# A change to a kernel

A Trainium2 kernel in Tile. Each change is traced through the code before it is run; then its result is given, and at the end why.

## The inputs

From the reference program:

~~~python
D_MODEL = 1024
BATCH = 1
SEQ = 256
DEPTH = 2
CHUNK = 64
MEM_LEN = 256
HEAD_GROUP = 64
A_WIDTH = 384
B_WIDTH = 320
C_WIDTH = 320
MIX_WIDTH = A_WIDTH + B_WIDTH + C_WIDTH
N_MIX_GROUPS = MIX_WIDTH // HEAD_GROUP
C_GROUPS = C_WIDTH // HEAD_GROUP
A_KERNEL = 31
B_KERNEL = 3
GMLP_BLOCK = 128
PROJ_WIDTH = 2 * A_WIDTH + 3 * B_WIDTH + 2 * C_WIDTH
X_HEADS = 4
X_HEAD_DIM = D_MODEL // X_HEADS
D_FF = 2816
N_EXPERTS = 8
TOP_K = 2
D_EXPERT = 3584
N_DENSE = (DEPTH + 1) // 2
N_MOE = DEPTH // 2
EPS = 1e-6
kernel_name = "hybrid_conv_gmlp_moe_encoder"
_drawn_inputs = setup_inputs
def setup_inputs(seed: int = 0) -> dict:
    key = jax.random.key(seed)
    ks = jax.random.split(key, 32)
    f32 = jnp.float32
    def nrm(k, shape, scale):
        return jax.random.normal(k, shape, f32) * scale
    def gain(k, shape):
        return 1.0 + 0.02 * jax.random.normal(k, shape, f32)
    return {
        "x": nrm(ks[0], (BATCH, SEQ, D_MODEL), 1.0),
        "mem": nrm(ks[1], (BATCH, MEM_LEN, D_MODEL), 1.0),
        "norm_mix_g": gain(ks[2], (DEPTH, D_MODEL)),
        "w_in": nrm(ks[3], (DEPTH, D_MODEL, PROJ_WIDTH), D_MODEL ** -0.5),
        "conv_a_w": nrm(ks[4], (DEPTH, A_KERNEL, A_WIDTH), A_KERNEL ** -0.5),
        "conv_a_b": nrm(ks[5], (DEPTH, A_WIDTH), 0.02),
        "ln_a_g": gain(ks[6], (DEPTH, A_WIDTH)),
        "ln_a_b": nrm(ks[7], (DEPTH, A_WIDTH), 0.02),
        "conv_b_w": nrm(ks[8], (DEPTH, B_KERNEL, B_WIDTH), B_KERNEL ** -0.5),
        "ln_c_g": gain(ks[9], (DEPTH, C_WIDTH)),
        "ln_c_b": nrm(ks[10], (DEPTH, C_WIDTH), 0.02),
        "gmlp_ws": nrm(ks[11], (DEPTH, C_GROUPS, GMLP_BLOCK, GMLP_BLOCK), GMLP_BLOCK ** -0.5),
        "gmlp_b": 1.0 + nrm(ks[12], (DEPTH, C_GROUPS, GMLP_BLOCK), 0.1),
        "mix_out_g": gain(ks[13], (DEPTH, MIX_WIDTH)),
        "w_mix_out": nrm(ks[14], (DEPTH, MIX_WIDTH, D_MODEL), MIX_WIDTH ** -0.5),
        "norm_x_g": gain(ks[15], (DEPTH, D_MODEL)),
        "norm_mem_g": gain(ks[16], (DEPTH, D_MODEL)),
        "w_xq": nrm(ks[17], (DEPTH, D_MODEL, D_MODEL), D_MODEL ** -0.5),
        "w_xkv": nrm(ks[18], (DEPTH, D_MODEL, 2 * D_MODEL), D_MODEL ** -0.5),
        "w_xo": nrm(ks[19], (DEPTH, D_MODEL, D_MODEL), D_MODEL ** -0.5),
        "norm_ffn_g": gain(ks[20], (DEPTH, D_MODEL)),
        "ffn_w_gate": nrm(ks[21], (N_DENSE, D_MODEL, D_FF), D_MODEL ** -0.5),
        "ffn_w_up": nrm(ks[22], (N_DENSE, D_MODEL, D_FF), D_MODEL ** -0.5),
        "ffn_w_down": nrm(ks[23], (N_DENSE, D_FF, D_MODEL), D_FF ** -0.5),
        "moe_router": nrm(ks[24], (N_MOE, D_MODEL, N_EXPERTS), D_MODEL ** -0.5),
        "moe_w_gate": nrm(ks[25], (N_MOE, N_EXPERTS, D_MODEL, D_EXPERT), D_MODEL ** -0.5),
        "moe_w_up": nrm(ks[26], (N_MOE, N_EXPERTS, D_MODEL, D_EXPERT), D_MODEL ** -0.5),
        "moe_w_down": nrm(ks[27], (N_MOE, N_EXPERTS, D_EXPERT, D_MODEL), D_EXPERT ** -0.5),
        "norm_final_g": gain(ks[28], (D_MODEL,)),
    }
def setup_inputs(seed=0):
    import zlib
    import numpy as np
    out = dict(_drawn_inputs(seed))
    spreads = {}
    factors = {'ln_c_g': 3.771,
     'ln_c_b': 3.247,
     'norm_x_g': 8.0,
     'norm_mem_g': 3.846,
     'norm_final_g': 7.483,
     'norm_ffn_g': 3.169}
    for name, (base, spread) in spreads.items():
        noise = np.random.default_rng([zlib.crc32(name.encode()), seed]).standard_normal(out[name].shape)
        drawn = base * np.exp(spread * noise) if base else spread * noise
        out[name] = __import__('jax').numpy.asarray(drawn.astype(out[name].dtype))
    for name, factor in factors.items():
        out[name] = (out[name] * factor).astype(out[name].dtype)
    return out
~~~

## The kernel

This version passes the check below. Parts that the changes do not touch are left out, as marked.

~~~python
import contextlib
import numpy as np
import concourse.bass as bass
from concourse import mybir
F32 = mybir.dt.float32
F32R = mybir.dt.float32r
BF16 = mybir.dt.bfloat16
I32 = mybir.dt.int32
AF = mybir.ActivationFunctionType
OP = mybir.AluOpType
AX = mybir.AxisListType
P = 128
D = 1024
S = 256
NT = S // P
KC = D // P
AW, BW, CW = 384, 320, 320
AK, BK = 31, 3
HEADS = 4
FF = 2816
NE = 8
FE = 3584
EPS = 1e-6
RSQRT_SEED = 1597463007.0
C_MIX, C_X, C_MEM, C_FFN, C_OUT = 0, 8, 16, 24, 32
C_AW, C_AB, C_BW, C_GB = 40, 133, 136, 145
NCC = 150
KORD = [6, 7, 4, 5, 3, 0, 1, 2]
ORDER = ["6 b s k a k 6 k m g 9 k r k k t x 8 k 8 k v1000 v",
         "6 b s k a k 6 k m g 9 k r k k t 8 k v1000 v"]
TAPS = [(3, 3, 2), (3, 3, 2)]
SPL = [(j * 512, min(512, FF - j * 512)) for j in range((FF + 511) // 512)]
R_BUFS = 18
M_BUFS = 5
SPLIT_BUFS = 5
SPLIT_AHEAD = 3
SMALL_BUFS = 24
def trunk(tc, x, mem, wa, wb, wc, wl0, wk1, wl1, wff, wmoe, cc, tk, moec, ident_d, gfin, out):
    nc = tc.nc
    PE, ACT, DVE = nc.tensor, nc.scalar, nc.vector
    with contextlib.ExitStack() as c:
        c.enter_context(tc.manual_schedule())
        cp = c.enter_context(tc.tile_pool(name="cp", bufs=1))
        rp = c.enter_context(tc.tile_pool(name="rp", bufs=R_BUFS))
        mp = c.enter_context(tc.tile_pool(name="mp", bufs=M_BUFS))
        hp = c.enter_context(tc.tile_pool(name="hp", bufs=SPLIT_BUFS))
        sp = c.enter_context(tc.tile_pool(name="sp", bufs=SMALL_BUFS))
        pp = c.enter_context(tc.tile_pool(name="pp", bufs=8, space=bass.MemoryType.PSUM))
        n_ = [0]
        def nm(s):
            n_[0] += 1
            return f"{s}{n_[0]}"
        def R(shape, dt=F32, s="r"):
            return rp.tile(shape, dt, name=nm(s), tag="r")
        def M(shape, dt=F32, s="m"):
            return mp.tile(shape, dt, name=nm(s), tag="m")
        def T(shape, dt=F32):
            return sp.tile(shape, dt, name=nm("t"), tag="t")
        def mm(s="mm"):
            return pp.tile([P, 512], F32, name=nm(s), tag="mm")
        h = [cp.tile([P, D], F32, name=f"h{t}") for t in range(NT)]
        ident = cp.tile([P, P], F32, name="ident")
        cct = cp.tile([P, 2 * NCC], F32, name="cct")
        warm = sp.tile([P, 1], F32, name="warm", tag="t")
        nc.gpsimd.memset(warm, 0.0)
        def table(f):
            ACT.activation(warm, warm, f)
# ... lines 68 to 72 left out
        def col(l, i, n=1):
            return cct[:, l * NCC + i:l * NCC + i + n]
        bg = []
        def pop(n):
            while n and bg:
                q = bg.pop(0)
                q.pop(0)()
                if q:
                    bg.append(q)
                n -= 1
        class Stream:
            def __init__(self, srcs, ahead):
                self.src = srcs
                self.parts = [(i, j, w, f) for i, (_, n, w, f) in enumerate(srcs) for j in range(n)]
                self.ahead = ahead
                self.raw, self.split, self.nd, self.ns, self.i = {}, {}, 0, 0, 0
            def dma(self, upto):
                while self.nd < min(upto, len(self.src)):
                    a, n, w, _ = self.src[self.nd]
                    r = R([P, n * w], s="w")
                    if self.nd:
                        nc.sync.dma_start(out=r, in_=a)
                    else:
                        for j in range(n):
                            nc.sync.dma_start(out=r[:, j * w:(j + 1) * w], in_=a[:, j * w:(j + 1) * w])
                    self.raw[self.nd] = r
                    self.nd += 1
            def do_split(self):
# ... lines 101 to 108 left out
                hi = hp.tile([P, w], F32R, name=nm("hi"), tag="hi")
                lo = hp.tile([P, w], F32R, name=nm("lo"), tag="lo")
# ... lines 111 to 114 left out
                self.dma(c + self.ahead)
            def get(self, held=0):
                i = self.i
                while self.ns < min(i + 1 + SPLIT_AHEAD, i - held + SPLIT_BUFS, len(self.parts)):
                    self.do_split()
                self.i += 1
                return self.split.pop(i)
            def many(self, n):
                return [self.get(held=j) for j in range(n)]
        def mm3(ps, ah, al, bh, bl, start, stop):
            PE.matmul(ps, ah, bh, start=start, stop=False)
            PE.matmul(ps, ah, bl, start=False, stop=False)
            PE.matmul(ps, al, bh, start=False, stop=stop)
        def tok(t):
            return slice(t * P, (t + 1) * P)
        def rsqrt(v, n):
# ... lines 131 to 146 left out
        class Rms:
            def __init__(self, src):
                self.src = src
                self.ss = T([P, NT, 2])
            def sq(self, t, n):
                src = self.src[t][:, n * 512:(n + 1) * 512]
                ACT.activation(M([P, 512], BF16, s="jk"), src, AF.Square, accum_out=self.ss[:, t, n:n + 1])
            def r(self):
                v = T([P, NT])
                DVE.tensor_tensor(v, self.ss[:, :, 0], self.ss[:, :, 1], op=OP.add)
                DVE.tensor_scalar(v, v, 1.0 / D, EPS, op0=OP.mult, op1=OP.add)
                return rsqrt(v, NT)
            def all(self):
                for t in range(NT):
                    for n in range(2):
                        self.sq(t, n)
                return self.r()
        def evict_hl(hi, lo, ps):
            ACT.activation(hi, ps, AF.Copy)
            DVE.tensor_tensor(lo, ps, hi.bitcast(F32), op=OP.subtract)
        def evict_bank(items):
            for hi, lo, ps, g in items:
                ACT.activation(hi, ps, AF.Copy, scale=g)
            for hi, lo, ps, g in items:
                DVE.scalar_tensor_tensor(lo, ps, g, hi.bitcast(F32), op0=OP.mult, op1=OP.subtract)
        class XT:
            def __init__(self, s="xt"):
                self.t = [R([P, 2, 4, S], F32R, s=s) for _ in range(2)]
            def hi(self, k, sl=slice(None)):
                return self.t[k // 4][:, 0, k % 4, sl]
            def lo(self, k, sl=slice(None)):
                return self.t[k // 4][:, 1, k % 4, sl]
        def transpose_in(xt, xs, l, gcol, ks):
            for k0 in range(0, len(ks), 2):
                kk = ks[k0:k0 + 2]
                ps = mm().rearrange("p (k s) -> p k s", k=2)
                for j, k in enumerate(kk):
                    for t in range(NT):
                        PE.transpose(ps[:, j, tok(t)], xs[:, t, k * P:(k + 1) * P], ident)
                evict_bank([(xt.hi(k), xt.lo(k), ps[:, j, :], col(l, gcol + k)) for j, k in enumerate(kk)])
        class Norm:
            def __init__(self, l, gcol, split=True):
                self.l, self.g, self.split = l, gcol, split
                self.xt = XT() if split else None
                self.xf = None if split else R([P, KC, S], s="xf")
                self.rms = Rms(h)
            def T(self, t, k0s=(0, 4)):
                for k0 in k0s:
                    ps = mm()
                    for j in range(4):
                        k = k0 + j
                        PE.transpose(ps[:, j * P:(j + 1) * P], h[t][:, k * P:(k + 1) * P], ident)
                    src = [(k0 + j, ps[:, j * P:(j + 1) * P], col(self.l, self.g + k0 + j)) for j in range(4)]
                    if self.split:
                        evict_bank([(self.xt.hi(k, tok(t)), self.xt.lo(k, tok(t)), p_, g) for k, p_, g in src])
                    else:
                        for k, p_, g in src:
                            if k0:
                                ev = lambda k=k, p_=p_, g=g: DVE.tensor_scalar(
                                    self.xf[:, k, tok(t)], p_, g, None, op0=OP.mult)
                                if t:
                                    bg.append([ev])
                                else:
                                    ev()
                            else:
                                ACT.activation(self.xf[:, k, tok(t)], p_, AF.Copy, scale=g)
            def stats(self):
                self.rms.sq(1, 1)
                self.r = self.rms.r()
        def proj_cm(st, xt, ps):
            wh, wl = st.get()
            for k in range(KC):
                w = slice(k * P, (k + 1) * P)
                mm3(ps, wh[:, w], wl[:, w], xt.hi(k), xt.lo(k), k == 0, k == KC - 1)
        def residual(accs, t, n):
            w = slice(n * 512, (n + 1) * 512)
            DVE.tensor_tensor(h[t][:, w], accs[t][n], h[t][:, w], op=OP.add)
        def out_parts(parts, ks, accs, src, first, last, nxt):
            for t in range(NT):
                for n in range(2):
# ... lines 227 to 237 left out
        def banks():
            return [[mm("acc") for _ in range(2)] for _ in range(NT)]
        def project_out(st, order, src, nxt, hook):
            accs = banks()
            for i, k in enumerate(order[:-3]):
                hook(i)
                out_parts([st.get()], [k], accs, src, i == 0, False, None)
            hook(KC - 3)
            out_parts(st.many(3), order[-3:], accs, src, False, True, nxt)
        class KV:
            def __init__(self, l):
                self.l = l
                self.k = [None, None]
                self.v = [None, None]
                self.nk = 0
                self.nv = 0
            def load(self):
                self.m = R([P, NT, D], s="mem")
                nc.sync.dma_start(out=self.m, in_=mem.rearrange("(t p) d -> p t d", p=P))
            def rows(self):
                return [self.m[:, t, :] for t in range(NT)]
            def stats(self):
                self.r = Rms(self.rows()).all()
            def scale(self):
                for t, m in enumerate(self.rows()):
                    ACT.activation(m, m, AF.Copy, scale=self.r[:, t:t + 1])
            def prep(self):
                self.mt = R([P, KC, S], s="mt")
                for b in range(KC // 2):
                    ps = mm().rearrange("p (k s) -> p k s", k=2)
                    for j in range(2):
                        for t in range(NT):
                            k = 2 * b + j
                            PE.transpose(ps[:, j, tok(t)], self.m[:, t, k * P:(k + 1) * P], ident)
                    for j in range(2):
                        k = 2 * b + j
                        ACT.activation(self.mt[:, k, :], ps[:, j, :], AF.Copy, scale=col(self.l, C_MEM + k))
# ... lines 275 to 289 left out
            def split_m(self, halves=(0, 1)):
                if halves[0] == 0:
                    self.ms = XT("ms")
                for i in halves:
                    t = self.ms.t[i]
                    src = self.mt[:, 4 * i:4 * i + 4, :]
                    ACT.activation(t[:, 0], src, AF.Copy)
                    DVE.tensor_tensor(t[:, 1], src, t[:, 0].bitcast(F32), op=OP.subtract)
# ... lines 298 to 314 left out
            def kh(self, hd, d, i):
                return self.k[hd // 2][:, i, hd % 2, d, :]
            def vh(self, hd, m, d, i):
                return self.v[hd // 2][:, i, hd % 2, m, d * P:(d + 1) * P]
# ... lines 319 to 333 left out
        def mixer(l, st, kv, norm, start):
# ... lines 335 to 339 left out
            def load_tk():
                nc.sync.dma_start(out=tkt, in_=tk[l])
                nc.gpsimd.memset(wst[64:128, :, 0:64], 0.0)
# ... lines 343 to 348 left out
            nc.gpsimd.memset(ga[:, :, 0:pa], 0.0)
            nc.gpsimd.memset(gb[:, :, 0:pb], 0.0)
            start()
            def rr(t):
                return norm.r[:, t:t + 1]
            def tap(dst, src, k, n, wc, bc=None):
                w = col(l, wc + k)[0:n]
                if k:
                    return lambda: DVE.scalar_tensor_tensor(dst, src[:, k:k + S], w, dst, op0=OP.mult, op1=OP.add)
                if bc is None:
                    return lambda: ACT.activation(dst, src[:, 0:S], AF.Copy, scale=w)
                return lambda: ACT.activation(dst, src[:, 0:S], AF.Identity, scale=w, bias=col(l, bc)[0:n])
            def a_block(i, hooks):
                z = token_group(st, xt, 1, 2 * P, 4, TAPS[l][0], hooks)
                g = M([P, NT, P], s="g")
                sg = M([P, NT, P], s="sg")
                for t in range(NT):
                    ACT.activation(sg[:, t, :], z[t][0][:, P:], AF.Sigmoid, scale=rr(t))
                for t in range(NT):
                    DVE.scalar_tensor_tensor(g[:, t, :], z[t][0][:, 0:P], rr(t), sg[:, t, :],
                                             op0=OP.mult, op1=OP.mult)
                def channels():
                    ps = mm()
                    for t in range(NT):
                        PE.transpose(ps[:, tok(t)], g[:, t, :], ident)
                    ACT.activation(ga[:, i, pa:], ps[:, 0:S], AF.Copy)
                    bg.append([tap(ca[:, i, :], ga[:, i, :], k, P, C_AW + i * AK, C_AB + i) for k in range(AK)])
                return channels
            todo = []
            for i in range(3):
                if todo:
                    hook = {0: todo.pop()}
                else:
                    hook = {}
                if i == 1:
                    hook[1] = load_tk
                todo.append(a_block(i, hook))
            hook = {0: todo.pop()}
            if l == 0:
                hook.update({2: kv.stats, 4: kv.scale})
            zb = token_group(st, xt, 3, BW, 1, TAPS[l][1], hook)
            y = R([P, NT, D], s="y")
            pr = []
            for t in range(NT):
                cg, p_, b_ = M([P, BW], s="cg"), M([P, BW], s="pr"), y[:, t, AW:AW + BW]
                ACT.activation(cg, zb[t][1], AF.Copy, scale=rr(t))
                DVE.scalar_tensor_tensor(p_, zb[t][2], rr(t), cg, op0=OP.mult, op1=OP.mult)
                ACT.activation(b_, zb[t][0], AF.Copy, scale=rr(t))
                pr.append(p_)
            def b_channels():
                for i, n in enumerate((P, P, 64)):
                    ps = mm()
                    for t in range(NT):
                        PE.transpose(ps[0:n, tok(t)], pr[t][:, i * P:i * P + n], ident)
                    ACT.activation(gb[0:n, i, pb:], ps[0:n, 0:S], AF.Copy)
                    bg.insert(0, [tap(cb[0:n, i, :], gb[0:n, i, :], k, n, C_BW + i * BK) for k in range(BK)])
            zc = token_group(st, xt, 2, CW, 1, TAPS[l][2], {1: b_channels, 4: kv.prep} if l == 0 else {1: b_channels})
            cv = []
            for t in range(NT):
                v, u = M([P, CW], s="cv"), y[:, t, AW + BW:]
                ACT.activation(v, zc[t][1], AF.Gelu_apprx_tanh, scale=rr(t))
                ACT.activation(u, zc[t][0], AF.Gelu_apprx_tanh, scale=rr(t))
                cv.append(v)
            table(AF.Silu)
            def ln(dst, src, g, b, on_dve):
                def stats():
                    mv = T([P, NT, 2])
                    for t in range(NT):
                        bs = T([P, 6])
                        DVE.bn_stats(bs, src[t])
                        DVE.bn_aggr(mv[:, t, :], bs)
                    v = T([P, NT])
# ... lines 421 to 424 left out
                    for t in range(NT):
                        if t < on_dve:
                            DVE.tensor_scalar(dst[t], src[t], mv[:, t, 0:1], r[:, t:t + 1],
                                              op0=OP.subtract, op1=OP.mult)
                        else:
                            ACT.activation(dst[t], src[t], AF.Identity, scale=r[:, t:t + 1], bias=nb[:, t:t + 1])
                def affine(t):
                    DVE.tensor_tensor(dst[t], dst[t], g, op=OP.mult)
                    DVE.tensor_tensor(dst[t], dst[t], b, op=OP.add)
                return stats, affine
            def group_rms(c0, n, on_act):
# ... lines 436 to 438 left out
                def squares(g0=0, g1=ng):
                    for t in range(NT):
                        q = M([P, (g1 - g0) * 64], s="sq")
                        sq.append(q)
                        if on_act:
                            for g in range(g0, g1):
                                w = slice((g - g0) * 64, (g - g0 + 1) * 64)
                                ACT.activation(q[:, w], y[:, t, c0 + g * 64:c0 + (g + 1) * 64], AF.Square,
                                               accum_out=ss[:, t * ng + g:t * ng + g + 1])
                        else:
                            ACT.activation(q, y[:, t, c0:c0 + n], AF.Square)
                def scale():
                    if not on_act:
                        for t in range(NT):
                            DVE.tensor_reduce(ss[:, t * ng:(t + 1) * ng], sq[t].rearrange("p (g c) -> p g c", c=64),
                                              axis=AX.X, op=OP.add)
                    v = T([P, NT * ng])
                    DVE.tensor_scalar(v, ss, 1.0 / 64, EPS, op0=OP.mult, op1=OP.add)
                    r = rsqrt(v, NT * ng)
                    for t in range(NT):
                        yv = y[:, t, c0:c0 + n].rearrange("p (g c) -> p g c", c=64)
                        DVE.tensor_tensor(yv, yv, r[:, t * ng:(t + 1) * ng].unsqueeze(2).to_broadcast([P, ng, 64]),
                                          op=OP.mult)
                return squares, scale
            sq_bc, sc_bc = group_rms(AW, BW + CW, True)
            sq_a, sc_a = group_rms(0, AW, False)
            def b_back():
                for t in range(NT):
                    ps = mm()
                    for i, n in enumerate((P, P, 64)):
                        PE.transpose(ps[:, i * P:i * P + n], cb[0:n, i, tok(t)], ident[0:n, 0:n])
                    b = y[:, t, AW:AW + BW]
                    DVE.tensor_tensor(b, ps[:, 0:BW], b, op=OP.mult)
                sq_bc(0, 5)
            cm = []
            def c_mix():
                for t in range(NT):
                    ps = mm()
                    for g in range(5):
                        w = slice(g * 64, (g + 1) * 64)
                        PE.matmul(ps[:, w], wst[:, g, :], cv[t][:, w], start=True, stop=True)
                    m = M([P, CW], s="mx")
                    for g in range(5):
                        w = slice(g * 64, (g + 1) * 64)
                        ACT.activation(m[:, w], ps[:, w], AF.Identity, bias=col(l, C_GB + g))
                    cm.append(m)
            def c_gate():
                for t in range(NT):
                    u = y[:, t, AW + BW:]
                    DVE.tensor_tensor(u, cm[t], u, op=OP.mult)
                sq_bc(5, 10)
            yt = XT()
            st_c, af_c = ln(cv, cv, lncg, lncb, 0)
            def affine_c():
                for t in range(NT):
                    af_c(t)
# ... lines 495 to 497 left out
            for w in ORDER[l].split():
                if w.isdigit():
                    pop(int(w))
                elif w[0] == "v":
                    kv.v_head(st, (lambda: pop(int(w[1:]))) if w[1:] else None)
                else:
                    acts[w]()
            pop(1000)
            aps = []
            for t in range(NT):
                ps = mm()
                for i in range(3):
                    PE.transpose(ps[:, i * P:(i + 1) * P], ca[:, i, tok(t)], ident)
                aps.append(ps[:, 0:AW])
            ya = [y[:, t, 0:AW] for t in range(NT)]
            st_a, af_a = ln(ya, aps, lnag, lnab, 1)
# ... lines 514 to 521 left out
            def hook(i):
                if i == 1:
                    sc_a()
                if i == 4:
                    transpose_in(yt, y, l, C_OUT, KORD[5:8])
            project_out(st, KORD, lambda k, t: (yt.hi(k, tok(t)), yt.lo(k, tok(t))), nxt, hook)
            return nxt
        def attention(l, st, kv, norm, nxt):
# ... lines 530 to 536 left out
            def qproj(hd):
                ps = mm().rearrange("p (d s) -> p d s", d=2)
                for d in range(2):
                    proj_cm(st, xt, ps[:, d, :])
                q[hd] = [M([P, 2, S], F32R, s="q") for _ in range(2)]
                evict_hl(q[hd][0], q[hd][1], ps)
            def scores(hd):
                ps = mm().rearrange("p (t s) -> p t s", t=2)
                qh, ql = q.pop(hd)
                for t in range(NT):
                    for d in range(2):
                        mm3(ps[:, t, :], qh[:, d, tok(t)], ql[:, d, tok(t)],
                            kv.kh(hd, d, 0), kv.kh(hd, d, 1), d == 0, d == 1)
                mx = T([P, NT])
# ... lines 551 to 555 left out
                for t in range(NT):
                    ACT.activation(e[:, t, :], ps[:, t, :], AF.Exp, bias=nb[:, t:t + 1], scale=r16[:, t:t + 1],
                                   accum_out=sm[:, t:t + 1])
                rs = T([P, NT])
# ... lines 560 to 563 left out
            def p_transpose(hd):
                ps = mm().rearrange("p (m s) -> p m s", m=2)
                e = p.pop(hd)
                for m in range(NT):
                    for t in range(NT):
                        PE.transpose(ps[:, m, tok(t)], e[:, t, m * P:(m + 1) * P], ident)
                pt[hd] = [M([P, NT, S], F32R, s="pt") for _ in range(2)]
                evict_hl(pt[hd][0], pt[hd][1], ps)
            def values(hd):
                ps = mm().rearrange("p (d s) -> p d s", d=2)
                ph, pl = pt.pop(hd)
                for d in range(2):
                    for m in range(NT):
                        mm3(ps[:, d, :], kv.vh(hd, m, d, 0), kv.vh(hd, m, d, 1),
                            ph[:, m, :], pl[:, m, :], m == 0, m == NT - 1)
                if hd % 2 == 0:
                    o[hd // 2] = R([P, 2, 2, 2, S], F32R, s="o")
                t = o[hd // 2]
                evict_hl(t[:, 0, hd % 2], t[:, 1, hd % 2], ps)
            def osrc(k, t):
                hd, d = k // 2, k % 2
                return tuple(o[hd // 2][:, i, hd % 2, d, tok(t)] for i in range(2))
            qproj(0)
            qproj(1)
# ... lines 588 to 597 left out
            def hook(i):
                if i == 2:
                    p_transpose(2)
                    p_transpose(3)
                if i == 3:
                    values(2)
                if i == 4:
                    values(3)
            project_out(st, list(range(KC)), osrc, nxt, hook)
        later = []
        def pe_later(n=1):
            for _ in range(n):
                if later:
                    later.pop(0)()
        class Step:
            ahead = before = mid = r = nxt = half = done = None
        def up(st, s, accs, mid=None):
            np_ = s.w // 128
            per = 1024 // s.w
            def part(i, wh, wl, t):
                for j in range(per):
                    k = i * per + j
                    w = slice(j * s.w, (j + 1) * s.w)
                    a, b = s.x(k, t)
                    mm3(accs[t][:, 0:s.w], a, b, wh[:, w], wl[:, w], k == 0, k == KC - 1)
            if mid and s.nt > 1:
                parts = st.many(np_)
                for t in range(s.nt):
                    for i in range(np_):
                        part(i, *parts[i], t)
                        if t == 0 and i == np_ // 2 - 1:
                            mid()
            else:
                for i in range(np_):
                    w = st.get()
                    for t in range(s.nt):
                        part(i, *w, t)
                    if mid and i == 1:
                        mid()
        def act_T(s):
# ... lines 638 to 640 left out
            for t in range(s.nt):
                ps = mm()
                for f in range(s.w // P):
                    PE.transpose(ps[:, f * P:(f + 1) * P], s.a[t][:, f * P:(f + 1) * P], ident)
                if s.nt > 1:
                    ah, al = both[:, t, 0], both[:, t, 1]
                else:
                    ah, al = M([P, 512], F32R, s="ah"), M([P, 512], F32R, s="al")
                evict_hl(ah[:, 0:s.w], al[:, 0:s.w], ps[:, 0:s.w])
                s.ah.append(ah)
                s.al.append(al)
        def down(st, s, hook=None):
            nf = s.w // P
            if s.first:
                s.box["acc"] = [[mm("acc") for _ in range(2)] for _ in range(s.nt)]
            accs = s.box["acc"]
            def src(f, t):
                fs = slice(f * P, (f + 1) * P)
                return s.ah[t][:, fs], s.al[t][:, fs]
            if s.nxt:
                out_parts(st.many(nf), list(range(nf)), accs, src, False, True, s.nxt)
                return
            def part(f, t, n, wh, wl):
                w = slice(n * 512, (n + 1) * 512)
                mm3(accs[t][n], *src(f, t), wh[:, w], wl[:, w], s.first and f == 0, s.last and f == nf - 1)
            for f in range(nf):
                w = st.get()
                for t in range(s.nt):
                    for n in range(2):
                        part(f, t, n, *w)
                        if s.half and f == nf - 1:
                            s.half(n, accs[t][n])
                if f == nf // 2 - 1 and hook:
                    hook()
            if s.done:
                s.done()
        def swiglu(st, steps):
            prev = None
            for s in steps:
                if s.before:
                    s.before()
                if s.ahead:
                    st.ahead = s.ahead
                g = [mm() for _ in range(s.nt)]
                up(st, s, g, s.mid)
                s.a = []
                for t in range(s.nt):
                    a = M([P, 512], s="a")
                    ACT.activation(a[:, 0:s.w], g[t][:, 0:s.w], AF.Silu, scale=s.r(t) if s.r else 1.0)
                    s.a.append(a)
                pe_later()
                if prev:
                    act_T(prev)
                pe_later()
                u = [mm() for _ in range(s.nt)]
                up(st, s, u)
                for t in range(s.nt):
                    a, b = s.a[t][:, 0:s.w], u[t][:, 0:s.w]
                    if s.r:
                        DVE.scalar_tensor_tensor(a, b, s.r(t), a, op0=OP.mult, op1=OP.mult)
                    else:
                        DVE.tensor_tensor(a, b, a, op=OP.mult)
                pe_later()
                if prev:
                    down(st, prev, None if s is not steps[-1] else lambda: act_T(s))
                pe_later()
                prev = s
            down(st, prev)
            pe_later(1000)
        def dense_ffn(st, norm, nxt, before):
            box = {}
            steps = []
            def first_mid():
                norm.T(1)
                table(AF.Silu)
                norm.stats()
            for i, (c0, w) in enumerate(SPL):
                s = Step()
                s.w, s.nt, s.box = w, NT, box
                s.x = lambda k, t: (norm.xt.hi(k, tok(t)), norm.xt.lo(k, tok(t)))
                s.r = lambda t: norm.r[:, t:t + 1]
                s.first, s.last = i == 0, i == len(SPL) - 1
                if i == 0:
                    s.mid = first_mid
                s.before = before.get(i)
                if s.last:
                    s.nxt = nxt
                steps.append(s)
            swiglu(st, steps)
        mct = cp.tile([P, 256], F32, name="mct")
        iota = mct[:, 128:256]
        tri = cp.tile([P, 2, P], BF16, name="tri")
        def load_moe():
            f = M([P, P], s="tri")
            nc.sync.dma_start(out=mct, in_=moec[:, 0:256])
            nc.sync.dma_start(out=f, in_=moec[:, 256:384])
            nc.gpsimd.tensor_copy(tri[:, 0, :], f)
            nc.gpsimd.memset(tri[:, 1, :], 1.0)
        def route(norm):
            rt = mct[:, 0:64].rearrange("p (k e) -> p k e", e=NE)
            earlier = mct[:, 64:128].rearrange("p (e f) -> p e f", f=NE)
            ps = mm()
            lp = ps[:, 0:NT * NE].rearrange("p (t e) -> p t e", t=NT)
            def logits(t, ks):
                for k in ks:
                    PE.matmul(lp[:, t, :], norm.xf[:, k, tok(t)], rt[:, k, :], start=k == 0, stop=k == KC - 1)
            norm.rms.sq(1, 1)
            norm.T(1, (0,))
            logits(0, range(4))
            norm.T(1, (4,))
            r = norm.rms.r()
            pop(1000)
            logits(0, range(4, KC))
            logits(1, range(KC))
            xn = R([P, NT, D], s="xn")
            for t in range(NT):
                ACT.activation(xn[:, t, :], h[t], AF.Copy, scale=r[:, t:t + 1])
            lg, rank = T([P, NT, NE]), T([P, NT, NE])
            DVE.tensor_copy(lg, lp)
            a, b = M([P, NT, NE, NE], s="rk"), M([P, NT, NE, NE], s="rk")
            other = lg.unsqueeze(2).to_broadcast([P, NT, NE, NE])
            mine = lg.unsqueeze(3).to_broadcast([P, NT, NE, NE])
            DVE.tensor_tensor(a, other, mine, op=OP.is_gt)
            DVE.tensor_tensor(b, other, mine, op=OP.is_equal)
            DVE.tensor_tensor(b, b, earlier.unsqueeze(1).to_broadcast([P, NT, NE, NE]), op=OP.mult)
            DVE.tensor_tensor(a, a, b, op=OP.add)
            DVE.tensor_reduce(rank, a, axis=AX.X, op=OP.add)
            one, two, sel = T([P, NT, NE]), T([P, NT, NE]), T([P, NT, NE])
            selb = T([P, NT, NE], BF16)
            DVE.tensor_scalar(selb, rank, 1.5, None, op0=OP.is_lt)
            DVE.tensor_scalar(sel, rank, 1.5, None, op0=OP.is_lt)
            pc = mm()
            pos = pc[:, 0:NT * NE].rearrange("p (t e) -> p t e", t=NT)
            cnt = pc[:, 32:32 + NE]
            PE.matmul(pos[:, 0, :], tri[:, 0, :], selb[:, 0, :], start=True, stop=True)
            PE.matmul(pos[:, 1, :], tri[:, 1, :], selb[:, 0, :], start=True, stop=False)
            PE.matmul(pos[:, 1, :], tri[:, 0, :], selb[:, 1, :], start=False, stop=True)
            PE.matmul(cnt, tri[:, 1, :], selb[:, 0, :], start=True, stop=False)
            PE.matmul(cnt, tri[:, 1, :], selb[:, 1, :], start=False, stop=True)
            slot = cp.tile([P, NT, NE], F32, name="slot")
            DVE.scalar_tensor_tensor(slot, pos, 1.0, sel, op0=OP.add, op1=OP.mult)
            comb = cp.tile([P, NT, NE], F32, name="comb")
            nmax = cp.tile([P, 1], I32, name="nmax")
            def weights():
                mxc = T([P, 1])
                DVE.tensor_reduce(mxc, cnt, axis=AX.X, op=OP.max)
                DVE.tensor_copy(nmax, mxc)
                DVE.tensor_scalar(one, rank, 0.5, None, op0=OP.is_lt)
                for t in range(NT):
                    DVE.tensor_scalar(lg[:, t, :], lg[:, t, :], r[:, t:t + 1], None, op0=OP.mult)
                DVE.tensor_tensor(two, sel, one, op=OP.subtract)
                m1, m2 = T([P, NT]), T([P, NT])
                a, b = T([P, NT, NE]), T([P, NT, NE])
                DVE.tensor_tensor(a, one, lg, op=OP.mult)
                DVE.tensor_tensor(b, two, lg, op=OP.mult)
                DVE.tensor_reduce(m1, a, axis=AX.X, op=OP.add)
                DVE.tensor_reduce(m2, b, axis=AX.X, op=OP.add)
                dm, ex, w1, w2 = T([P, NT]), T([P, NT]), T([P, NT]), T([P, NT])
                DVE.tensor_tensor(dm, m2, m1, op=OP.subtract)
                ACT.activation(ex, dm, AF.Exp)
                DVE.tensor_scalar(w1, ex, 1.0, None, op0=OP.add)
                DVE.reciprocal(w1, w1)
                DVE.tensor_tensor(w2, w1, ex, op=OP.mult)
                for t in range(NT):
                    DVE.tensor_scalar(one[:, t, :], one[:, t, :], w1[:, t:t + 1], None, op0=OP.mult)
                    DVE.scalar_tensor_tensor(comb[:, t, :], two[:, t, :], w2[:, t:t + 1], one[:, t, :],
                                             op0=OP.mult, op1=OP.add)
            return (slot, comb, nmax, xn), weights
        class Final:
            def load(self):
                self.x, self.g = R([P, NT, D], s="fin"), R([P, D], s="gf")
                nc.sync.dma_start(out=self.g, in_=gfin)
                self.rms = Rms(h)
            def half(self, t, n):
                w = slice(n * 512, (n + 1) * 512)
                self.rms.sq(t, n)
                nc.gpsimd.tensor_tensor(self.x[:, t, w], h[t][:, w], self.g[:, w], op=OP.mult)
            def write(self):
                r = self.rms.r()
                for n in range(2):
                    w = slice(n * 512, (n + 1) * 512)
                    DVE.tensor_scalar(self.x[:, 0, w], self.x[:, 0, w], r[:, 0:1], None, op0=OP.mult)
                    ACT.activation(self.x[:, 1, w], self.x[:, 1, w], AF.Copy, scale=r[:, 1:2])
                    for t in range(NT):
                        nc.sync.dma_start(out=out[t * P:(t + 1) * P, w], in_=self.x[:, t, w])
        def moe_pass(l, st, routed, base, presplit=0, mid=None):
            slot, comb, nmax, xn = routed
            if base:
                here = T([P, NT, NE])
                DVE.tensor_scalar(here, slot, -float(base), None, op0=OP.add)
                slot = here
            xg, scat = {}, {}
            fin = Final()
            def gather(e):
                box = {}
                def one_hot():
                    pg = M([P, NT, P], s="pg")
                    for t in range(NT):
                        DVE.tensor_scalar(pg[:, t, :], iota, slot[:, t, e:e + 1], None,
                                          op0=OP.is_equal)
                    box["pg"] = pg
                    xg[e] = R([P, 2, KC, P], F32R, s="xg")
                def block(k0):
                    ps = mm()
                    for j in range(4):
                        kk = slice((k0 + j) * P, (k0 + j + 1) * P)
                        for t in range(NT):
                            PE.matmul(ps[:, j * P:(j + 1) * P], xn[:, t, kk], box["pg"][:, t, :],
                                      start=t == 0, stop=t == NT - 1)
                    evict_bank([(xg[e][:, 0, k0 + j], xg[e][:, 1, k0 + j], ps[:, j * P:(j + 1) * P],
                                 col(l, C_FFN + k0 + j)) for j in range(4)])
                def back():
                    ps = mm()
                    for t in range(NT):
                        PE.transpose(ps[:, tok(t)], box["pg"][:, t, :], ident)
                    scat[e] = M([P, S], F32R, s="sc")
                    ACT.activation(scat[e], ps[:, 0:S], AF.Copy)
                return [one_hot, lambda: block(0), lambda: block(4), back]
            def finish(e):
                y = []
                def half(n, acc):
                    if not n:
                        y.append(R([P, 2, D], F32R, s="y"))
                    w = slice(n * 512, (n + 1) * 512)
                    evict_hl(y[0][:, 0, w], y[0][:, 1, w], acc)
                def part(t, n):
                    ps = mm()
                    w = slice(n * 512, (n + 1) * 512)
                    sc = scat[e][:, tok(t)]
                    PE.matmul(ps, sc, y[0][:, 0, w], start=True, stop=False)
                    PE.matmul(ps, sc, y[0][:, 1, w], start=False, stop=True)
                    DVE.scalar_tensor_tensor(h[t][:, w], ps, comb[:, t, e:e + 1], h[t][:, w],
                                             op0=OP.mult, op1=OP.add)
                    if e == NE - 1:
                        fin.half(t, n)
                def done():
                    if e < NE - 1:
                        later.append(lambda: None)
                    for n in range(2):
                        for t in range(NT):
                            later.append(lambda t=t, n=n: part(t, n))
                    if e == NE - 1:
                        later.append(fin.write)
                return half, done
            for i, f in enumerate(gather(0)):
                f()
                if i == 0:
                    for _ in range(presplit):
                        st.do_split()
            steps = []
            nj = FE // 512
            for e in range(NE):
                box = {}
                for j in range(nj):
                    s = Step()
                    s.w, s.nt, s.box = 512, 1, box
                    s.x = lambda k, t, e=e: (xg[e][:, 0, k], xg[e][:, 1, k])
                    s.first, s.last = j == 0, j == nj - 1
                    if s.last:
                        s.half, s.done = finish(e)
                    if s.last and e == NE - 1:
                        s.before = fin.load
                    if j == 3 and e + 1 < NE:
                        s.before = lambda e=e + 1: later.extend(gather(e))
                    if e == 0 and j == 0:
                        s.mid = mid
                    if e == 0:
                        s.ahead = {2: R_BUFS - 3, 5: R_BUFS - 4}.get(j)
                    steps.append(s)
            swiglu(st, steps)
        def seq(a, n, w, full=False):
            return [(a[i], n, w, full) for i in range(a.shape[0])]
        def group(l):
            return seq(wa[l], 2, 1024) + seq(wb[l], 2, 3 * BW) + seq(wc[l], 2, 2 * CW)
        def rest(a):
            n = a.shape[0] - 16
            return seq(a[0:n], 2, 1024, True) + seq(a[n:], 2, 1024)
        st = Stream(group(0) + rest(wl0) + seq(wff, 2, 1024) + seq(wk1[0:1], 1, 1024, True) + group(1)
                    + seq(wk1[1:2], 1, 1024, True) + rest(wl1) + seq(wmoe, 2, 1024), 3)
        st.dma(3)
        kv = KV(0)
        kv.load()
        norm = Norm(0, C_MIX)
        def start0():
            norm.T(0)
            st.do_split()
            norm.T(1)
            st.do_split()
            norm.r = norm.rms.all()
        norm = mixer(0, st, kv, norm, start0)
        nxt = Norm(0, C_FFN)
        attention(0, st, kv, norm, nxt)
        st.ahead = 6
        kv1 = KV(1)
        norm, nxt = nxt, Norm(1, C_MIX)
        dense_ffn(st, norm, nxt, {1: kv1.load, 2: kv1.stats, 3: kv1.scale, 4: kv1.prep, 5: kv1.split_m})
        st.ahead = 3
        load_moe()
        norm = nxt
        def start1():
            kv1.k_block(st)
            table(AF.Sigmoid)
            norm.T(1)
            norm.stats()
        norm = mixer(1, st, kv1, norm, start1)
        nxt = Norm(1, C_FFN, split=False)
        attention(1, st, kv1, norm, nxt)
        st.ahead = R_BUFS - 2
        routed, weights = route(nxt)
        moe_pass(1, st, routed, 0, 3, weights)
        nv = nc.values_load(routed[2][0:1, 0:1], min_val=0, max_val=S)
        with tc.If(nv > P):
            moe_pass(1, Stream(seq(wmoe, 2, 1024), 5), routed, P)
def _halves(blocks):
    a = np.stack(blocks)
    n = a.shape[0]
    return np.ascontiguousarray(a.reshape(n // 2, 2, P, 1024).transpose(0, 2, 1, 3).reshape(n // 2, P, 2048))
def _cm(w, cols):
    return w[:, cols].reshape(KC, P, P).transpose(1, 0, 2).reshape(P, 1024)
def _groups(a):
    w = a["w_in"]
    ga = np.stack([_halves([
        np.concatenate([w[l][:, o + i * P:o + (i + 1) * P] for o in (0, AW)], 1)
        .reshape(2, 4, P, 2 * P)[g].transpose(1, 0, 2).reshape(P, 1024)
        for i in range(3) for g in range(2)]) for l in range(2)])
    out = [ga]
    for c0, n in ((2 * AW, 3 * BW), (2 * AW + 3 * BW, 2 * CW)):
        v = w[:, :, c0:c0 + n]
        out.append(np.ascontiguousarray(
            v.reshape(2, KC // 2, 2, P, n).transpose(0, 1, 3, 2, 4).reshape(2, KC // 2, P, 2 * n)))
    return out
def _dense(l, a):
    def r(o, n):
        return list(range(o, o + n))
    wkv = a["w_xkv"][l]
    kb = [_cm(wkv, r(i * P, P)) for i in range(KC)]
    vb = []
    for hd in range(HEADS):
        v = wkv[:, D + hd * 256:D + (hd + 1) * 256].reshape(2, 4, P, 256)
        vb += [v[i].transpose(1, 0, 2).reshape(P, 1024) for i in range(2)]
    wm = a["w_mix_out"][l]
    mo = [wm[k * P:(k + 1) * P] for k in KORD]
    q = [_cm(a["w_xq"][l], r(i * P, P)) for i in range(KC)]
    xo = [a["w_xo"][l][k * P:(k + 1) * P] for k in range(KC)]
    rest = vb[0:6] + mo + vb[6:8] + q + xo
    if l == 0:
        return _halves(kb + rest)
    return np.stack(kb[0:2]), _halves(kb[2:8] + rest)
def _ffn_blocks(wg, wu, wd, spl):
    def up(w, c0, n):
        per = 1024 // n
        b = w[:, c0:c0 + n].reshape(KC // per, per, P, n)
        return [b[i].transpose(1, 0, 2).reshape(P, 1024) for i in range(KC // per)]
    def dn(c0, n):
        return [wd[c0 + f * P:c0 + (f + 1) * P] for f in range(n // P)]
    return [(up(wg, c0, n), up(wu, c0, n), dn(c0, n)) for c0, n in spl]
def _pipeline(steps):
    blocks = []
    prev = None
    for g, u, d in steps:
        blocks += g + u
        if prev is not None:
            blocks += prev
        prev = d
    return blocks + prev
def _layout(a):
# ... lines 1007 to 1014 left out
    steps = []
    for e in range(NE):
        steps += _ffn_blocks(a["moe_w_gate"][0, e], a["moe_w_up"][0, e], a["moe_w_down"][0, e],
                             [(j * 512, 512) for j in range(FE // 512)])
# ... lines 1019 to 1021 left out
    for l in range(2):
# ... lines 1023 to 1025 left out
        for i in range(3):
            cc[l, :, C_AW + i * AK:C_AW + (i + 1) * AK] = a["conv_a_w"][l][:, i * P:(i + 1) * P].T
            cc[l, :, C_AB + i] = a["conv_a_b"][l][i * P:(i + 1) * P]
            n = P if i < 2 else 64
            cc[l, 0:n, C_BW + i * BK:C_BW + (i + 1) * BK] = a["conv_b_w"][l][:, i * P:i * P + n].T
        cc[l, :, C_GB:C_GB + 5] = a["gmlp_b"][l].T
# ... lines 1032 to 1039 left out
    mc = np.zeros((P, 384), np.float32)
    mc[:, 0:64] = a["moe_router"][0].reshape(KC, P, NE).transpose(1, 0, 2).reshape(P, 64)
    mc[:, 64:128] = np.tril(np.ones((NE, NE), np.float32), -1).reshape(1, 64)
    mc[:, 128:256] = np.arange(1, P + 1, dtype=np.float32)[None]
    mc[:, 256:384] = np.triu(np.ones((P, P), np.float32), 1)
    f["moec"] = mc
    f["ident"] = np.eye(P, dtype=np.float32)
    f["gfin"] = np.ascontiguousarray(np.broadcast_to(a["norm_final_g"][None], (P, D)))
    return f
_INS = ["x", "mem", "wa", "wb", "wc", "wl0", "wk1", "wl1", "wff", "wmoe", "cc", "tk", "moec", "ident", "gfin"]
_OUTS = [((S, D), "float32")]
def kernel(**inputs):
# ... lines 1052 to 1057 left out
    for name in _INS:
        a = np.ascontiguousarray(laid[name])
        arrays[f"in_{name}_dram"] = a
        args.append(nc.dram_tensor(f"in_{name}_dram", a.shape, mybir.dt.from_np(a.dtype), kind="ExternalInput").ap())
    for i, (shape, dtype) in enumerate(_OUTS):
        dt = mybir.dt.from_np(np.dtype(dtype))
        args.append(nc.dram_tensor(f"out_{i}_dram", shape, dt, kind="ExternalOutput").ap())
# ... lines 1065 to 1069 left out
~~~

## The check

Each version is built for the chip and then run in the instruction-level simulator with its race detector on. The run must end, and the outputs must be finite and agree with the reference within bounds. A version can fail by a data race, a semaphore race, a deadlock, NaN or inf, wrong values, a read of memory that it has not written, or a refusal by the build. The simulator fills memory that was never written with NaN and refuses most reads of bytes that still belong to an earlier tile. Tile gives a tile its slot at its first write; tiles of one tag take their slots in the order in which the code first writes them, while other ready work may be reordered; a deadlock over slots is found when the kernel is built. The race detector takes semaphore waits and drains, with what follows from them, as order. Queue order serves between TensorE's matmuls and transposes, except in the row-tile case below; on another engine it does not order a compute instruction's write after an earlier compute instruction's read, whatever the distance. It also counts as data races, when nothing orders them, two engines on one PSUM bank and 32-partition quadrant, reads included; two matmuls from different row tiles of one tiling mode into one bank and quadrant; and two Pool instructions in which different Q7 cores both read or both write the same 16 partitions, the cores being counted from each operand's start partition. A wait on an engine's compute instruction covers its earlier compute instructions. Most reads of SBUF or PSUM bytes last written under another tensor's name are refused, padding included.

## Change 1, to the kernel above

~~~diff
--- before.py
+++ after.py
@@ -752,9 +752,6 @@
             pop(1000)
             logits(0, range(4, KC))
             logits(1, range(KC))
-            xn = R([P, NT, D], s="xn")
-            for t in range(NT):
-                ACT.activation(xn[:, t, :], h[t], AF.Copy, scale=r[:, t:t + 1])
             lg, rank = T([P, NT, NE]), T([P, NT, NE])
             DVE.tensor_copy(lg, lp)
             a, b = M([P, NT, NE, NE], s="rk"), M([P, NT, NE, NE], s="rk")
@@ -805,7 +802,7 @@
                     DVE.tensor_scalar(one[:, t, :], one[:, t, :], w1[:, t:t + 1], None, op0=OP.mult)
                     DVE.scalar_tensor_tensor(comb[:, t, :], two[:, t, :], w2[:, t:t + 1], one[:, t, :],
                                              op0=OP.mult, op1=OP.add)
-            return (slot, comb, nmax, xn), weights
+            return (slot, comb, nmax, r, []), weights
         class Final:
             def load(self):
                 self.x, self.g = R([P, NT, D], s="fin"), R([P, D], s="gf")
@@ -824,20 +821,24 @@
                     for t in range(NT):
                         nc.sync.dma_start(out=out[t * P:(t + 1) * P, w], in_=self.x[:, t, w])
         def moe_pass(l, st, routed, base, presplit=0, mid=None):
-            slot, comb, nmax, xn = routed
+            slot, comb, nmax, r, saved = routed
             if base:
                 here = T([P, NT, NE])
                 DVE.tensor_scalar(here, slot, -float(base), None, op0=OP.add)
                 slot = here
             xg, scat = {}, {}
             fin = Final()
+            def save():
+                saved.append(R([P, NT, D], s="hs"))
+                for t in range(NT):
+                    ACT.activation(saved[0][:, t, :], h[t], AF.Copy)
             def gather(e):
                 box = {}
                 def one_hot():
                     pg = M([P, NT, P], s="pg")
                     for t in range(NT):
-                        DVE.tensor_scalar(pg[:, t, :], iota, slot[:, t, e:e + 1], None,
-                                          op0=OP.is_equal)
+                        DVE.tensor_scalar(pg[:, t, :], iota, slot[:, t, e:e + 1], r[:, t:t + 1],
+                                          op0=OP.is_equal, op1=OP.mult)
                     box["pg"] = pg
                     xg[e] = R([P, 2, KC, P], F32R, s="xg")
                 def block(k0):
@@ -845,14 +846,18 @@
                     for j in range(4):
                         kk = slice((k0 + j) * P, (k0 + j + 1) * P)
                         for t in range(NT):
-                            PE.matmul(ps[:, j * P:(j + 1) * P], xn[:, t, kk], box["pg"][:, t, :],
+                            src = saved[0][:, t, kk] if saved else h[t][:, kk]
+                            PE.matmul(ps[:, j * P:(j + 1) * P], src, box["pg"][:, t, :],
                                       start=t == 0, stop=t == NT - 1)
                     evict_bank([(xg[e][:, 0, k0 + j], xg[e][:, 1, k0 + j], ps[:, j * P:(j + 1) * P],
                                  col(l, C_FFN + k0 + j)) for j in range(4)])
                 def back():
                     ps = mm()
-                    for t in range(NT):
-                        PE.transpose(ps[:, tok(t)], box["pg"][:, t, :], ident)
+                    pg = M([P, NT, P], s="pb")
+                    for t in range(NT):
+                        DVE.tensor_scalar(pg[:, t, :], iota, slot[:, t, e:e + 1], None, op0=OP.is_equal)
+                    for t in range(NT):
+                        PE.transpose(ps[:, tok(t)], pg[:, t, :], ident)
                     scat[e] = M([P, S], F32R, s="sc")
                     ACT.activation(scat[e], ps[:, 0:S], AF.Copy)
                 return [one_hot, lambda: block(0), lambda: block(4), back]
@@ -882,7 +887,9 @@
                     if e == NE - 1:
                         later.append(fin.write)
                 return half, done
-            for i, f in enumerate(gather(0)):
+            first = gather(0)
+            later.append(first.pop())
+            for i, f in enumerate(first):
                 f()
                 if i == 0:
                     for _ in range(presplit):
@@ -905,7 +912,9 @@
                     if e == 0 and j == 0:
                         s.mid = mid
                     if e == 0:
-                        s.ahead = {2: R_BUFS - 3, 5: R_BUFS - 4}.get(j)
+                        s.ahead = {2: R_BUFS - 2, 4: R_BUFS - 3, 5: R_BUFS - 4}.get(j)
+                        if j == 5 and not base:
+                            s.before = save
                     steps.append(s)
             swiglu(st, steps)
         def seq(a, n, w, full=False):
@@ -945,7 +954,7 @@
         norm = mixer(1, st, kv1, norm, start1)
         nxt = Norm(1, C_FFN, split=False)
         attention(1, st, kv1, norm, nxt)
-        st.ahead = R_BUFS - 2
+        st.ahead = R_BUFS - 1
         routed, weights = route(nxt)
         moe_pass(1, st, routed, 0, 3, weights)
         nv = nc.values_load(routed[2][0:1, 0:1], min_val=0, max_val=S)
~~~

### Trace

1. The diff, hunk by hunk.
   - `route`: removes `xn`, an R tile (tag "r", 18 slots) with two ACT writes.
   - `route` return: `(slot, comb, nmax, r, [])`. `r` is a tag "t" tile that must now outlive `weights` too.
   - `moe_pass` head: unpacks `r, saved`. It adds `save()`, one R tile "hs" written by ACT from `h`. `one_hot` now multiplies by `r`.
   - `block`: the stationary operand is `saved[0]` if present, else `h[t]`.
   - `back`: a new M tile "pb" (tag "m", 5 slots) for the unscaled one-hot.
   - `gather(0)`: `back` is deferred into `later`.
   - Step setup: `s.ahead` goes from `{2: 15, 5: 14}` to `{2: 16, 4: 15, 5: 14}`, and `save` is `before` of j=5 only when `not base`.
   - Caller: `st.ahead` goes from 16 to 17 before the first pass.

2. Values. Formerly the matmul gave sum of (h·r)·onehot; now it gives sum of h·(onehot·r). `op0=OP.is_equal, op1=OP.mult` yields r at the match and 0 elsewhere, so `xg` differs only by rounding. `back` must not carry r, because `comb` alone weights the scatter; it rebuilds a pure 0/1 tile from `slot`. `r[:, t:t + 1]` and `slot[:, t, e:e + 1]` are both fp32 `[P, 1]` scalars, and the Trainium skill's vector scalar rules ask only that two such scalars share a dtype. Legal.

3. Is `h` still unmodified when it is read directly? `part` adds into `h`. For e=0 it is queued by `done()` inside the `down(st, prev)` that runs during e=1, j=0. That `down` is followed by one `pe_later()`, which pops the `None` filler, so the parts run in e=1, j=1. `gather(0)` runs before the steps and `gather(1)` is queued at e=0, j=3. `save` runs at e=0, j=5. `gather(2)` runs at e=1, j=3, where `saved` is non-empty. In the second pass `saved` is filled from the start. Every block sees the old `h`.

4. Is `scat[0]` written before use? `later` holds `back` alone when step 0 starts, and the first `pe_later()` pops it. Its first reader is `part` in e=1, j=1. The write comes far earlier.

5. M slots (5), at j=3 of e=0. The sequence is a3, `one_hot` (pg), then `act_T` (ah, al once a2 has been transposed), with scat0 live: scat0, a3, pg, ah, al = 5, unchanged by the diff. `back` comes after `down`, when ah and al are done, and pg ended at `block(4)`: scat0, a3, pb, scat1 = 4. At j=4, a4, scat0, scat1, ah and al make 5, with pb gone. The new tile replaces pg's former life past `block(4)`. At step 0, a0, pb and scat0 make 3. M fits.

6. Tag "t": `r` holds one of 24 slots for both passes, and `here` one more in the second. `weights` has rank, one, sel, lg, two, m1, m2, a, b, dm, ex, w1, w2, mxc, r at most, 15. This fits.

7. PSUM: in step 0, `pc` lives until `weights` has read `cnt`, beside g, u and the bank of `back`. That is 4 of 8 banks.

8. R slots, first pass. `self.dma(c + self.ahead)` leaves sources c to c+ahead-1 loaded, where c is the source of the last split part. Attention ends with `st.many(3)`: held=2 gives ns = i+3, so two MoE parts are already split. `presplit` 3 makes five, so the last part is 4 and c=2. Sources 2 to 18 are live, which is 17. `xf` ended with the logits. `xg[0]` makes 18 of 18. It fits, since `xn` is gone.

9. R slots, first pass, e=0. A 512-wide step takes 4 gate + 4 up parts, plus 4 down parts from j=1. At j=3, ahead is 16: 16 + xg0 + xg1 = 18. At j=4 it becomes 15. At j=5 `save` adds hs: 15 + xg0 + xg1 + hs = 18. Then 14 takes effect, and y arrives after xg0's last read: 14 + xg1 + hs + y = 17. The first pass is balanced exactly.

10. R slots, second pass. Is the same schedule right there? The call is `moe_pass(1, Stream(seq(wmoe, 2, 1024), 5), routed, P)`. It starts at ahead 5, but the `s.ahead` line has no `base` condition, so j=2 sets 16. Here hs is live from the beginning: `saved` was filled in the first pass, and `src = saved[0][:, t, kk]` reads it until `gather(7)`.
    - j=2: 16 raw + hs + xg0 = 18. Full.
    - j=3: `later.extend(gather(1))`. The gate parts run, `one_hot` is popped, then `block(0)` after `act_T(prev)`. It writes `xg[1]` for the first time: a 19th tile.
    - The old numbers were 15 + xn + xg0 + xg1 = 18.

11. Could parity save it, with source c already fully split? Parts taken by then: j=0 takes 8, j=1 takes 12, j=2 takes 12, and the j=3 gate takes 4, so 36. `get` keeps ns = i + 1 + 3, and i = 35 gives ns = 39. The last split part is 38, the first half of source 19. Its second half, part 39, is split only by the next `get`. `dma(19 + 16)` has loaded sources 19 to 34, a full 16. Parity gives no slack.

12. What could free a slot before `xg[1]`? Source 19 needs part 39, requested in program order after `block(0)`. xg0 is read until the up half of j=6. hs is needed beyond that. First-pass tiles (fin, raw, y) have had their last readers. So in written order nothing releases one. `evict_bank` writes `xg[1]` with `ACT.activation(hi, ps, AF.Copy, scale=g)`, which would wait on ACT, and the second up of j=3 comes behind it. The engine of the splits is in left-out lines of `do_split`, so whether part 39 could slip ahead is not settled by that code. `tc.manual_schedule()` points to written order, in which it cannot.

13. Does it matter whether the branch is taken? The body under `tc.If(nv > P)` is traced and given slots whatever `nv` is at run time, so a shortage there shows at build time.

14. Remaining places: `routed[2]` is still `nmax`. `later` is emptied by `pe_later(1000)` before the second pass. The removed ACT copies of `xn` carried only dependencies of `xn`, and the direct `h` reads get their own.

15. Weighing. Arithmetic, operand rules, M, "t" and PSUM all close. The one fault is in the R pool of the second pass: the prefetch of 16 at j=2 was raised on the premise that no saved copy is live, true only in the first pass. Demand reaches 19 of 18 at e=0, j=3, with releases only behind the blocked write. The forecast is a slot deadlock found at the build. The remaining doubt is whether later split work may be scheduled ahead.

Verdict before the run: it deadlocks (chance of passing: 12 in 100).

### Result

The version deadlocked.

~~~text
DeadlockException: Deadlock detected!
Tile xg3247_15339 (needed by I-15358, InstActivation from kernel.py::169) is waiting for a slot of tag 'r' of pool 'rp' (bufs=18); all of that tag's slots are held by hs1171_6835, w3193_15132, w3194_15134, w3195_15136, w3196_15138, w3197_15140, w3198_15142, w3199_15144, w3200_15146, w3203_15158, w3208_15180, w3218_15214, w3223_15236, w3228_15259, w3233_15281, w3239_15304, w3244_15326, xg3108_14812.
If the tiles on a line above must be live at the same time, raise bufs= for their tag or give some of them another tag.
  line 1074, in kernel: with _tile.TileContext(nc) as tc:
~~~

## Trying a fix

Step 10 found it: in the second pass, R_BUFS - 2 at j=2 permits 16 raw tiles. The message's holders are those, w3193_15132 to w3244_15326, plus hs1171_6835 and xg3108_14812: 18. xg3247_15339, the next expert's gathered tile, is the nineteenth.

~~~diff
--- before.py
+++ after.py
@@ -913,5 +913,5 @@
                         s.mid = mid
                     if e == 0:
-                        s.ahead = {2: R_BUFS - 2, 4: R_BUFS - 3, 5: R_BUFS - 4}.get(j)
+                        s.ahead = {2: R_BUFS - (3 if base else 2), 4: R_BUFS - 3, 5: R_BUFS - 4}.get(j)
                         if j == 5 and not base:
                             s.before = save
~~~

With base set, j=2 now gives 15 raw tiles, so j=3 holds 15 + hs + two xg = 18. From j=5 on, 14 + hs + xg + y is 17. The first pass keeps its counts, and its slots were already granted, since the deadlock arose after them. No tile or read is added. The remaining risk is a fault hidden behind the build, in the values or in the long-lived r inside the branch, and it looks small. Chance of passing: 91 in 100.

The patched version passed the check.

The build now grants slots in both passes and the values agree, so the count of 18 at j=3 held; the patched version was not run on a chip. The patch cures the fault for the check by removing the excess demand, and adds no ordering edge. It gives up one prefetched source from j=2 to j=4 of expert 0 in the second pass; the first pass keeps the change's depths. The entries for j=4 and j=5 need no mending.

## Why change 1 failed

The rule that decides the case is the check's slot rule, which the message repeats: a tile can be first written only when one of its tag's 18 slots is free, and a shortage is found when the kernel is built.

Before the change, `xn` was live from `route` until the last gather of the second pass, and the one entry of `R_BUFS - 3` at j=2 left room for it in each pass. After the change the saved copy is first written at j=5 of expert 0 in the first pass and is live from the start of the second, while the raised entry of `R_BUFS - 2` at j=2 served both.

On a chip. The build stops while the instructions are being ordered, so no program exists and nothing reaches a chip.

The trace in hindsight. The forecast was right, and by the right cause. Step 10 decided it, and step 11's count of sources 19 to 34 is what the holder list shows.

Step 12 rested partly on a left-out line, the split's engine in `do_split`, and on a guess from `manual_schedule` about written order; the result bears the forecast out, since part 39 did not free a slot in time. It also bears out step 13: the body under `tc.If` is given slots while building. The patched version's pass agrees with the first-pass counts of steps 8 and 9, which it leaves as they were.

To carry over. When a change retunes prefetch depth in a function that is traced twice, recount the pool's slots for each call separately, including tiles that the earlier call leaves live, at the first write of each new tile.
